# A change to a kernel

A Trainium2 kernel in raw Bass. Each change is traced through the code before it is run; then its result is given, and at the end why.

## The inputs

From the reference program:

~~~python
D_MODEL = 1024
BATCH = 1
SEQ = 512
DEPTH = 2
WINDOWS = (128, 512, 2048)
DILATIONS = (1, 4, 16)
N_GROUPS = 3
HEADS_PER_GROUP = 8
HEAD_DIM = 128
N_ATTN_HEADS = N_GROUPS * HEADS_PER_GROUP
ATTN_OUT_WIDTH = HEADS_PER_GROUP * HEAD_DIM
QKV_WIDTH = N_GROUPS * 3 * HEADS_PER_GROUP * HEAD_DIM
NUM_BUCKETS = 32
MAX_DISTANCE = 2048
LRU_WIDTH = D_MODEL
LRU_BLOCKS = 4
LRU_BLOCK_WIDTH = LRU_WIDTH // LRU_BLOCKS
LRU_CONV_WIDTH = 4
LRU_C = 8.0
D_FF = 3 * D_MODEL
FFN_CONV_WIDTH = 3
RMS_EPS = 1e-6
NEG_INF = -1e30
N_ATTN_LAYERS = (DEPTH + 1) // 2
N_LRU_LAYERS = DEPTH // 2
HEAD_DIM_2 = 64
Q_BLOCK = 128
ROPE_THETA = 10000.0
EPS = 1e-6
NSA_HEADS = 8
NSA_KV_GROUPS = 2
NSA_CMP_LEN = 32
NSA_CMP_STRIDE = 16
NSA_CMP_HIDDEN = 128
NSA_SEL_LEN = 64
NSA_SEL_TOPK = 16
NSA_WINDOW = 512
FORCE_SCORE = 1e9
NSA_WIDTH = NSA_HEADS * HEAD_DIM_2
NSA_KV_WIDTH = NSA_KV_GROUPS * HEAD_DIM_2
FOX_HEADS = 8
FOX_WIDTH = FOX_HEADS * HEAD_DIM_2
MEM_LEN = 256
MEM_HEADS = 4
N_BRANCH = 3
def setup_inputs(seed=0):
    out = dict(first_inputs(seed))
    for name, value in second_inputs(seed + 1).items():
        if name != "x":
            out[name + "_2"] = value
    return out
def setup_inputs(seed=0):
    import zlib
    import numpy as np
    out = dict(_drawn_inputs(seed))
    spreads = {}
    factors = {'lru_ga_b': 8.0,
     'lru_gx_b': 8.0,
     'mem_2': 2.729,
     'norm_g_2': 6.051,
     'mem_norm_g_2': 8.0,
     'nsa_q_norm_2': 8.0,
     'nsa_k_norm_2': 8.0,
     'cmp_pe_k_2': 8.0,
     'cmp_w1_k_2': 3.739,
     'cmp_w2_k_2': 3.663,
     'cmp_pe_v_2': 8.0,
     'fox_q_norm_2': 8.0,
     'fox_k_norm_2': 8.0,
     'mem_q_norm_2': 8.0,
     'mem_k_norm_2': 8.0}
    for name, (base, spread) in spreads.items():
        noise = np.random.default_rng([zlib.crc32(name.encode()), seed]).standard_normal(out[name].shape)
        drawn = base * np.exp(spread * noise) if base else spread * noise
        out[name] = __import__('jax').numpy.asarray(drawn.astype(out[name].dtype))
    for name, factor in factors.items():
        out[name] = (out[name] * factor).astype(out[name].dtype)
    return out
~~~

## The kernel

This version passes the check below. Parts that the changes do not touch are left out, as marked.

~~~python
from contextlib import ExitStack
import numpy as np
import concourse.bass as bass
from concourse import mybir
F32 = mybir.dt.float32
F32R = mybir.dt.float32r
BF16 = mybir.dt.bfloat16
I32 = mybir.dt.int32
ACT = mybir.ActivationFunctionType
ALU = mybir.AluOpType
AX_X = mybir.AxisListType.X
P = 128
T = 512
D = 1024
DC = D // P
TT = T // P
FC = 3 * D // P
NEG = -1.0e30
SLOTS = 3
EPS = 1e-6
HEADS = 8
GROUPS = 3
DIL = 4
BIAS_W = T + 2 * P
HD = 64
M = 256
MT = M // P
CMP_L, CMP_S = 32, 16
NC = T // CMP_S - 1
LAYER_COLS = 2 * DC + 9 + 2 * CMP_L + P + HD
C_NORM, C_MEMNORM, C_GAINS, C_PE, C_W2 = 0, DC, 2 * DC, 2 * DC + 9, 2 * DC + 9 + 2 * CMP_L
G_NSA_Q, G_CMP_K, G_SEL_K, G_WIN_K, G_FOX_Q, G_FOX_K, G_MEM_Q, G_MEM_K, G_FOX_BIAS = range(9)
K_COS, K_SIN, K_ROT, K_MASK, K_CMASK, K_HALF, K_SEL, K_PART = 0, T, 2 * T, 2 * T + P, 2 * T + 2 * P, 2 * T + 3 * P, 2 * T + 3 * P + 2, 2 * T + 3 * P + 10
CONST_COLS = K_PART + 3
F_ROW = 64
N_COLS = 8 * 8
class Signal:
    def __init__(self, sem):
        self.sem, self.n, self.value, self.counted, self.engine = sem, 0, {}, False, None
    def on(self, instruction, key=None, by=1):
        instruction.then_inc(self.sem, by)
        if not self.counted:
            assert self.engine in (None, instruction.name), "events of one semaphore come from one engine"
            self.engine = instruction.name
        self.n += by
        self.value[key] = self.n
        return self.sem, self.n
    def __getitem__(self, key):
        return self.sem, self.value[key] if self.counted else 1
class Signals:
    def __init__(self, nc, ctx):
        self.every = []
        def new(name):
            self.every.append(Signal(ctx.enter_context(nc.semaphore(name))))
            return self.every[-1]
        self.unit_loaded = [new(f"unit_loaded_{s}") for s in range(SLOTS)]
        self.gains_loaded, self.ident_loaded = new("gains_loaded"), new("ident_loaded")
        self.x_loaded = [new(f"x_loaded_{k}") for k in range(DC // 2)]
        self.lru_loaded, self.taps_loaded = new("lru_cols_loaded"), new("taps_loaded")
        self.bias_loaded = [new(f"bias_loaded_{s}") for s in range(2)]
        self.consts_loaded = new("consts_loaded")
        self.w1_loaded, self.mem_loaded = new("cmp_w1_loaded"), new("mem_loaded")
        self.out_stored = new("out_stored")
        self.unit_hi, self.unit_split = new("unit_hi_done"), new("unit_split")
        self.unit_multiplied = new("unit_multiplied")
        self.tokens_summed, self.factor_spread = new("tokens_summed"), new("factor_spread")
        self.logits_ready, self.turned = new("logits_ready"), new("turned")
        self.weighted, self.rows_turned = new("values_weighted"), new("rows_turned")
        self.rotated, self.compressed = new("rotated"), new("compressed")
        self.hi_done, self.squared = new("hi_done"), new("squared")
        self.wide_ready, self.bank_copied = new("factor_wide_ready"), new("bank_copied")
        self.exponentials, self.turned_out = new("exponentials_done"), new("turned_copied_out")
        self.rows_out, self.act_step = new("rows_copied_out"), new("function_applied")
        self.forget_biased = new("forget_biased")
        self.ones_set = new("ones_set")
        self.lo_done, self.factor_found = new("lo_done"), new("factor_found")
        self.evicted, self.residual_added = new("bank_evicted"), new("residual_added")
        self.squares_added, self.dve_step = new("squares_added"), new("vector_step_done")
        self.biased, self.maximum, self.normalized = new("logits_biased"), new("maximum_found"), new("rows_normalized")
        self.stored, self.roped = new("output_stored"), new("roped")
        self.prepared, self.gate_rows, self.short_turned_out = new("layer_prepared"), new("gate_rows_ready"), new("short_turned_copied_out")
class Counting:
    def __init__(self, name):
        self.name = name
    def op(self, *args, **kw):
        return self
    matmul = activation = dma_start = op
    tensor_tensor = scalar_tensor_tensor = tensor_scalar = tensor_copy = op
    tensor_tensor_scan = reduce_max = reciprocal = memset = op
    wait_ge = then_inc = op
class Area:
    def __init__(self, nc, at):
        self.nc, self.at = nc, at
    def take(self, name, shape, dt=F32):
        t = self.nc.alloc_sbuf_tensor_at(name, shape, dt, offset=self.at)
        size = 1
        for n in shape[1:]:
            size *= n
        self.at += -(-size * (2 if dt == BF16 else 4) // 32) * 32
        return t
class Factor:
    def __init__(self, area, name, n_tiles=TT, heads=False):
        self.by_token = area.take(f"{name}_by_token", [P, TT])
        self.wide = area.take(f"{name}_wide", [P, n_tiles * P])
        if heads:
            self.by_head = area.take(f"{name}_by_head", [P, 2 * TT])
            self.by_square = {h: area.take(f"{name}_square{h}", [P, h * TT]) for h in (1, 2)}
        self.tmp = [area.take(f"{name}_tmp{j}", [P, TT]) for j in range(2)]
class Norm:
    def __init__(self, name, src, gain, hi, lo, sq, r, n_tiles=TT, banks=(7, 6), heads=False):
        self.name, self.src, self.gain, self.hi, self.lo, self.sq, self.r = name, src, gain, hi, lo, sq, r
        self.n_tiles, self.n, self.banks, self.heads = n_tiles, n_tiles * P, banks, heads
        self.wide = r.wide[:, 0:n_tiles * P]
    def head_factor(self, heads):
        r, w = self.r, self.n_tiles * heads
        return (r.by_token if heads == 1 else r.by_head)[:, 0:w], r.by_square[heads][:, 0:w]
class Core:
    def __init__(self, nc, ctx, t):
        self.nc, self.t, self.s = nc, t, Signals(nc, ctx)
        self.bank = [ctx.enter_context(nc.psum_tensor(f"bank{b}", [P, T], F32)) for b in range(8)]
        a = Area(nc, 1152)
        self.w_raw = [a.take(f"w_raw{s}", [P, D]) for s in range(SLOTS)]
        self.w_hi = [a.take(f"w_hi{s}", [P, D], F32R) for s in range(SLOTS)]
        self.w_lo = [a.take(f"w_lo{s}", [P, D], F32R) for s in range(SLOTS)]
        self.x = a.take("x_res", [P, DC, T])
        self.narrow = [a.take(f"narrow{j}", [P, 8]) for j in range(3)]
        self.ident, self.ones = a.take("ident", [P, P]), a.take("ones", [P, P])
        self.gains = a.take("gains", [P, N_COLS])
        self.lru, self.taps = a.take("lru_cols", [P, 72]), a.take("taps", [P, 16 * FC])
        self.block_one(a.at)
        self.block_two(a.at)
        self.u = 0
    def block_one(self, at):
        a = Area(self.nc, at)
        self.rate = a.take("log_a_rate", [P, DC])
        self.hi, self.lo = a.take("in_hi", [P, DC, T], F32R), a.take("in_lo", [P, DC, T], F32R)
        self.y, self.acc = a.take("out_y", [P, DC, T]), a.take("out_squares", [P, T])
        self.sq = [a.take(f"square{j}", [P, T]) for j in range(2)]
        self.r = Factor(a, "factor")
        stage = a.at
        a = Area(self.nc, stage)
        self.oh, self.ol = a.take("attn_o_hi", [P, DC, T], F32R), a.take("attn_o_lo", [P, DC, T], F32R)
        self.decay = [a.take(f"decay_work{j}", [P, DC]) for j in range(4)]
        self.q = [[a.take(f"q{s}{g}", [P, DIL, P]) for g in range(GROUPS)] for s in range(2)]
        self.k = [[a.take(f"k{s}{g}", [P, DIL, P]) for g in range(GROUPS)] for s in range(2)]
        self.v = [[a.take(f"v{s}{g}", [P, TT, P]) for g in range(GROUPS)] for s in range(2)]
        self.vt = [a.take(f"vt{g}", [P, DIL, P]) for g in range(GROUPS)]
        self.bias = [a.take(f"bias{s}", [P, DIL * T + 2 * P]) for s in range(2)]
        self.logit = [a.take(f"logit{s}", [P, BIAS_W]) for s in range(2)]
        self.pt = [a.take(f"pt{s}", [P, BIAS_W]) for s in range(2)]
        self.stat = [a.take(f"stat{s}", [P, 4]) for s in range(2)]
        a = Area(self.nc, stage)
        self.hid_hi, self.hid_lo = a.take("ffn_hidden_hi", [P, FC, T], F32R), a.take("ffn_hidden_lo", [P, FC, T], F32R)
        self.cg = [a.take(f"ffn_g{j}", [P, T]) for j in range(2)]
        self.cv = [a.take(f"ffn_v{j}", [P, T]) for j in range(2)]
        self.raw = [a.take(f"ffn_raw{j}", [P, T]) for j in range(2)]
        a = Area(self.nc, stage)
        self.xb = a.take("xb", [P, DC, T])
        self.sh, self.sl = a.take("split_hi", [P, DC, T], F32R), a.take("split_lo", [P, DC, T], F32R)
        self.ga, self.gx, self.th = (a.take(n, [P, DC, T]) for n in ("gate_a", "gate_x", "tanh_sqrt_h"))
        self.lru_t = [a.take(f"lru_t{j}", [P, T]) for j in range(2)]
        self.lru_raw = [a.take(f"lru_raw{j}", [P, T]) for j in range(2)]
    def block_two(self, at):
        right = Area(self.nc, 220608)
        self.maskb, self.identb = right.take("mask_bf", [P, 2 * P], BF16), right.take("ident_bf", [P, P], BF16)
        self.cols = right.take("both_layers_cols", [P, 2, LAYER_COLS])
        self.kk = right.take("consts", [P, CONST_COLS])
        a = Area(self.nc, at)
        a.at += -(-LAYER_COLS * 4 // 32) * 32
        self.zh, self.zl = a.take("z_hi", [P, DC, T], F32R), a.take("z_lo", [P, DC, T], F32R)
        self.zr = Factor(a, "z_factor", heads=True)
        self.o_all = a.take("o_all", [P, 12, T])
        flat = self.o_all[:, :, :].rearrange("p a b -> p (a b)")
        self.w1 = flat[:, 0:CMP_L * P]
        self.xw = flat[:, CMP_L * P:CMP_L * (P + 2 * NC)].rearrange("p (l n) -> p l n", l=CMP_L)
        inner = a.at
        self.nsa_q, self.mem_q = a.take("nsa_q", [P, 4, T]), a.take("mem_q", [P, 4, T])
        self.sel_k, self.win_k = a.take("sel_k", [P, T]), a.take("win_k", [P, T])
        self.sel_v, self.win_v = a.take("sel_v", [P, TT, P]), a.take("win_v", [P, TT, P])
        self.mem_k, self.mem_v = a.take("mem_k", [P, 4, M]), a.take("mem_v", [P, MT, T])
        self.cmp_k, self.cmp_v = a.take("cmp_k", [P, NC]), a.take("cmp_v", [NC, P])
        self.gate = a.take("gate_rows", [P, TT, 32])
        self.fox_base, self.fox_rhs = a.take("fox_base", [P, T], BF16), a.take("fox_rhs", [P, T], BF16)
        work = a.at
        self.ep_sq = [a.take(f"ep_sq{j}", [P, T]) for j in range(2)]
        self.ep_vt = [a.take(f"ep_vt{j}", [P, T]) for j in range(2)]
        self.ep_rope = [a.take(f"ep_rope{j}", [P, T]) for j in range(2)]
        self.ep_nar = [[a.take(f"ep_nar{s}{j}", [P, 2 * TT]) for j in range(3)] for s in range(2)]
        self.ep_wide = [a.take(f"ep_wide{j}", [P, T]) for j in range(2)]
        self.kc = [a.take(n, [P, T]) for n in ("cmp_src_k", "cmp_src_v")]
        self.gs, self.fr = a.take("gate_cols", [P, T]), a.take("forget", [P, T])
        self.fw = [a.take(f"forget_work{j}", [P, T]) for j in range(3)]
        self.mem_sq = [a.take(f"mem_square{j}", [P, M]) for j in range(2)]
        self.mem_r = Factor(a, "mem_factor", MT, heads=True)
        self.hid = a.take("cmp_hidden", [P, 2 * NC])
        self.parts = [a.take(f"fox_part{j}", [P, T], BF16) for j in range(3)]
        self.cmp_sq = a.take("cmp_squares", [P, NC])
        self.cmp_nar = [a.take(f"cmp_nar{j}", [NC, 2]) for j in range(3)]
        self.cmp_wide = a.take("cmp_wide", [NC, P])
        a = Area(self.nc, 196032)
        self.ml, self.mh, self.mem = a.take("mem_lo", [P, DC, M], F32R), a.take("mem_hi", [P, DC, M], F32R), a.take("mem_in", [P, DC, M])
        a = Area(self.nc, 196032)
        self.fox_v, self.fox_k, self.fox_q = (a.take(n, [P, 4, T]) for n in ("fox_v", "fox_k", "fox_q"))
        a = Area(self.nc, work)
        self.at_p = [a.take(f"at_p{j}", [P, T]) for j in range(3)]
        self.at_pt = [a.take(f"at_pt{j}", [P, T]) for j in range(3)]
        self.at_st = [a.take(f"at_st{j}", [P, 6]) for j in range(6)]
        self.nq = [a.take(f"nsa_q_half{j}", [P, T]) for j in range(2)]
        self.fq = [a.take(f"fox_q_half{j}", [P, T]) for j in range(2)]
        self.fb = [a.take(f"fox_base_head{j}", [P, T], BF16) for j in range(2)]
        self.o_rows = [a.take(f"o_rows{j}", [P, TT, P]) for j in range(3)]
        a = Area(self.nc, inner)
        self.zoh, self.zol = a.take("oz_hi", [P, 12, T], F32R), a.take("oz_lo", [P, 12, T], F32R)
        late = a.at
        self.silu = [a.take(f"silu{j}", [P, T]) for j in range(3)]
        a = Area(self.nc, late)
        self.uh, self.ul = a.take("u_hi", [P, DC, T], F32R), a.take("u_lo", [P, DC, T], F32R)
    def gain(self, kind, layer):
        k = (kind * 2 + layer) * DC
        return self.gains[:, k:k + DC]
    def norms(self):
        return {
            "attn": Norm("attn", self.x, self.gain(0, 0), self.hi, self.lo, self.sq, self.r),
            "ffn0": Norm("ffn0", self.x, self.gain(2, 0), self.hi, self.lo, self.cg, self.r),
            "lru": Norm("lru", self.x, self.gain(0, 1), self.hi, self.lo, self.lru_t, self.r),
            "ffn1": Norm("ffn1", self.x, self.gain(2, 1), self.hi, self.lo, self.cg, self.r),
        }
    def layer_norm(self, layer):
        return Norm(("z", layer), self.x, self.cols[:, layer, C_NORM:C_NORM + DC], self.zh, self.zl, self.ep_sq, self.zr, heads=True)
    def memory_norm(self, layer):
        return Norm(("mem", layer), self.mem, self.cols[:, layer, C_MEMNORM:C_MEMNORM + DC], self.mh, self.ml, self.mem_sq, self.mem_r,
                    MT, banks=(4, 4), heads=True)
KINDS = [("v", 0), ("v", 1), ("v", 2), ("q", 0), ("k", 0), ("q", 1), ("k", 1), ("q", 2), ("k", 2)]
def unit_order():
    out = [("qkv", 9 * h + j) for h in range(HEADS) for j in range(9)]
    out += [("attn_out", n) for n in range(DC)]
    for layer in range(2):
        if layer:
            out += [("lru_in", n) for n in range(DC)] + [("lru_gates", b) for b in range(4)]
            out += [("lru_gb", n) for n in range(DC)] + [("lru_out", n) for n in range(DC)]
        out += [("up", layer, n, half) for n in range(FC) for half in range(2)]
        out += [("down", layer, n, q) for n in range(DC) for q in range(3)]
    for layer in range(2):
        out += [("z", layer, m) for m in range(35)]
        out += [("silu", layer, n) for n in range(12)]
        for i in range(4):
            out += [("merge", layer, i, j) for j in range(6)] + [("branch", layer, i, br) for br in range(3)]
        out += [("w_out", layer, n) for n in range(DC)]
    return out
def pe_unit(pe, c, key, jobs):
    assert c.order[c.u] == key, (c.order[c.u], key)
    hi, lo = c.w_hi[c.u % SLOTS], c.w_lo[c.u % SLOTS]
    pe.wait_ge(*c.s.unit_split[c.u])
    for out, tiles, start, stop in jobs:
        for n, (tile, rh, rl) in enumerate(tiles):
            w = slice(tile * P, tile * P + P)
            pe.matmul(out, hi[:, w], rh, start=start and n == 0, stop=False)
            pe.matmul(out, hi[:, w], rl, start=False, stop=False)
            last = pe.matmul(out, lo[:, w], rh, start=False, stop=stop and n == len(tiles) - 1)
    pe_unit_done(c, key, last)
def pe_unit_done(c, key, last):
    _, value = c.s.unit_multiplied.on(last, c.u)
    c.s.unit_multiplied.value[key] = value
    c.u += 1
def pe_project(pe, c, key, out, hi, lo, k0=0, start=True, stop=True):
    pe_unit(pe, c, key, [(out, [(k, hi[:, k0 + k, :], lo[:, k0 + k, :]) for k in range(DC)], start, stop)])
def pe_together(pe, c, keys, outs, hi, lo, ready):
    first = c.u
    assert c.order[first:first + len(keys)] == keys
    for k in range(DC):
        if ready(k):
            pe.wait_ge(*ready(k))
        w = slice(k * P, k * P + P)
        for u, out in enumerate(outs):
            if k == 0:
                pe.wait_ge(*c.s.unit_split[first + u])
            wh, wl = c.w_hi[(first + u) % SLOTS], c.w_lo[(first + u) % SLOTS]
            pe.matmul(out, wh[:, w], hi[:, k, :], start=k == 0, stop=False)
            pe.matmul(out, wh[:, w], lo[:, k, :], start=False, stop=False)
            last = pe.matmul(out, wl[:, w], hi[:, k, :], start=False, stop=k == DC - 1)
            if k == DC - 1:
                pe_unit_done(c, keys[u], last)
        yield
def pe_sum_tokens(pe, c, bank, sq, n_tiles, first, last, key):
    for t in range(n_tiles):
        m = pe.matmul(bank[:, t:t + 1], sq[:, t * P:t * P + P], c.ones[:, 0:1], start=first and t == 0, stop=last, skip_group_check=True)
    c.s.tokens_summed.on(m, key)
def pe_spread(pe, c, bank, r, n_tiles, key):
    for t in range(n_tiles):
        m = pe.matmul(bank[:, t * P:t * P + P], r[:, t:t + 1].to_broadcast([P, P]), c.ident[:, :], is_transpose=True)
    c.s.factor_spread.on(m, key)
def pe_norm_sum(pe, c, z, k):
    pe.wait_ge(*c.s.squared[z.name, k])
    pe_sum_tokens(pe, c, c.bank[z.banks[0]], z.sq[k % 2], z.n_tiles, k == 0, k == DC - 1, (z.name, k))
def pe_norm_spread(pe, c, z):
    pe.wait_ge(*c.s.factor_found[z.name])
    pe_spread(pe, c, c.bank[z.banks[1]], z.r.by_token, z.n_tiles, z.name)
def pe_norm_start(pe, c, z, keys):
    pieces = pe_together(pe, c, keys[0:2], [c.bank[0][:, :], c.bank[1][:, :]], z.hi, z.lo, lambda k: c.s.lo_done[z.name, k])
    for k in range(DC):
        next(pieces)
        pe_norm_sum(pe, c, z, k)
    for _ in pieces:
        pass
    pe_project(pe, c, keys[2], c.bank[2][:, :], z.hi, z.lo)
    pe_norm_spread(pe, c, z)
    pe.wait_ge(*c.s.wide_ready[z.name])
def pe_post_begin(pe, c, name):
    pe.wait_ge(*c.s.squares_added[name, DC - 1])
    pe.wait_ge(*c.s.bank_copied[name, DC - 1])
    pe_sum_tokens(pe, c, c.bank[7], c.acc, TT, True, True, ("post", name))
    pe.wait_ge(*c.s.factor_found["post", name])
    pe_spread(pe, c, c.bank[6], c.narrow[0], TT, ("post", name))
def act_norm_chunk(act, c, z, k):
    c.s.hi_done.on(act.activation(z.hi[:, k, :], z.src[:, k, :], ACT.Copy, scale=z.gain[:, k:k + 1]), (z.name, k))
    if k >= 2:
        act.wait_ge(*c.s.tokens_summed[z.name, k - 2])
    c.s.squared.on(act.activation(z.sq[k % 2][:, 0:z.n], z.src[:, k, :], ACT.Square), (z.name, k))
def act_norm_wide(act, c, z):
    act.wait_ge(*c.s.factor_spread[z.name])
    c.s.wide_ready.on(act.activation(z.wide, c.bank[z.banks[1]][:, 0:z.n], ACT.Copy), z.name)
def dve_norm_chunk(dve, c, z, k):
    dve.wait_ge(*c.s.hi_done[z.name, k])
    c.s.lo_done.on(dve.scalar_tensor_tensor(z.lo[:, k, :], z.src[:, k, :], z.gain[:, k:k + 1], z.hi[:, k, :].bitcast(F32),
                                            ALU.mult, ALU.subtract), (z.name, k))
def dve_rsqrt(dve, c, r, ss, tmp, scale, factor=None):
    m, a = tmp
    step = c.s.dve_step
    if factor is None:
        d = step.on(dve.tensor_scalar(m, ss, scale, EPS, ALU.mult, ALU.add))
    else:
        d = step.on(dve.scalar_tensor_tensor(m, ss, scale, factor[1], ALU.mult, ALU.mult))
        dve.wait_ge(*d)
        d = step.on(dve.tensor_scalar(m, m, EPS, None, ALU.add))
    dve.wait_ge(*d)
    d = step.on(dve.tensor_scalar(a.bitcast(I32), m.bitcast(I32), 1, None, ALU.logical_shift_right))
    dve.wait_ge(*d)
    d = step.on(dve.tensor_scalar(r.bitcast(I32), a.bitcast(I32), -1.0, float(0x5F3759DF), ALU.mult, ALU.add))
    for turn in range(3):
        dve.wait_ge(*d)
        d = step.on(dve.tensor_tensor(a, r, r, ALU.mult))
        dve.wait_ge(*d)
        d = step.on(dve.scalar_tensor_tensor(a, a, -0.5, m, ALU.mult, ALU.mult))
        dve.wait_ge(*d)
        last = dve.scalar_tensor_tensor(r, a, 1.5, r, ALU.add, ALU.mult)
        if turn < 2 or factor is not None:
            d = step.on(last)
    if factor is not None:
        dve.wait_ge(*d)
        last = dve.tensor_tensor(r, r, factor[0], ALU.mult)
    return last
def dve_norm_factor(dve, c, z):
    dve.wait_ge(*c.s.tokens_summed[z.name, DC - 1])
    n, r = z.n_tiles, z.r
    found = dve_rsqrt(dve, c, r.by_token[:, 0:n], c.bank[z.banks[0]][:, 0:n], [a[:, 0:n] for a in r.tmp], 1.0 / D)
    c.s.factor_found.on(found, z.name)
def dve_norm_heads(dve, c, z):
    n, r = z.n_tiles, z.r
    dve.wait_ge(*c.s.factor_found[z.name])
    c.s.dve_step.on(dve.tensor_tensor(r.by_square[1][:, 0:n], r.by_token[:, 0:n], r.by_token[:, 0:n], ALU.mult))
    d = c.s.dve_step.on(dve.tensor_copy(r.by_head[:, 0:2 * n].rearrange("p (t h) -> p t h", h=2), r.by_token[:, 0:n].unsqueeze(2).to_broadcast([P, n, 2])))
    dve.wait_ge(*d)
    c.s.prepared.on(dve.tensor_tensor(r.by_square[2][:, 0:2 * n], r.by_head[:, 0:2 * n], r.by_head[:, 0:2 * n], ALU.mult), z.name)
def dve_post_begin(dve, c, name, gain):
    dve.wait_ge(*c.s.tokens_summed["post", name])
    r, m, a = [b[:, 0:TT] for b in c.narrow]
    c.s.factor_found.on(dve_rsqrt(dve, c, r, c.bank[7][:, 0:TT], (m, a), 1.0 / D), ("post", name))
    dve.wait_ge(*c.s.factor_spread["post", name])
    dve_post_scale(dve, c, name, gain, 0)
def dve_post_scale(dve, c, name, gain, k):
    c.s.dve_step.on(dve.scalar_tensor_tensor(c.sq[k % 2][:, :], c.y[:, k, :], gain[:, k:k + 1], c.bank[6][:, :], ALU.mult, ALU.mult), (name, k))
def dve_post_chunk(dve, c, name, gain, k):
    if k + 1 < DC:
        if k >= 1:
            dve.wait_ge(*c.s.residual_added[name, k - 1])
        dve_post_scale(dve, c, name, gain, k + 1)
    dve.wait_ge(*c.s.dve_step[name, k])
    c.s.residual_added.on(dve.tensor_tensor(c.x[:, k, :], c.x[:, k, :], c.sq[k % 2][:, :], ALU.add), (name, k))
def act_norm_start(act, c, z, came):
    for k in range(DC):
        act.wait_ge(*came(k))
        act_norm_chunk(act, c, z, k)
    act_norm_wide(act, c, z)
def dve_norm_start(dve, c, z, post=None, gain=None):
    if post:
        dve_post_begin(dve, c, post, gain)
    for k in range(DC + 1):
        if post and k < DC:
            dve_post_chunk(dve, c, post, gain, k)
        if k >= 1:
            dve_norm_chunk(dve, c, z, k - 1)
    dve_norm_factor(dve, c, z)
    if z.heads:
        dve_norm_heads(dve, c, z)
    dve.wait_ge(*c.s.wide_ready[z.name])
def pe_out(pe, c, name, keys, hi, lo, banks, pieces=1, ready=None, begun=0):
    for n in range(begun, DC):
        if n >= len(banks):
            pe.wait_ge(*c.s.bank_copied[name, n - len(banks)])
        for q in range(pieces):
            if ready and n == begun and ready(q):
                pe.wait_ge(*ready(q))
            pe_project(pe, c, keys[n * pieces + q], c.bank[banks[n % len(banks)]][:, :], hi, lo, q * DC, q == 0, q == pieces - 1)
def act_out(act, c, name, keys, banks, pieces=1):
    for n in range(DC):
        b = c.bank[banks[n % len(banks)]]
        act.wait_ge(*c.s.unit_multiplied[keys[n * pieces + pieces - 1]])
        if n >= 2:
            act.wait_ge(*c.s.squares_added[name, n - 2])
        c.s.squared.on(act.activation(c.sq[n % 2][:, :], b[:, :], ACT.Square), (name, n))
        c.s.bank_copied.on(act.activation(c.y[:, n, :], b[:, :], ACT.Copy), (name, n))
def dve_out(dve, c, name):
    d = c.s.dve_step.on(dve.memset(c.acc[:, :], 0.0))
    for n in range(DC):
        dve.wait_ge(*d)
        dve.wait_ge(*c.s.squared[name, n])
        d = c.s.squares_added.on(dve.tensor_tensor(c.acc[:, :], c.acc[:, :], c.sq[n % 2][:, :], ALU.add), (name, n))
def residues(ap):
    return ap.rearrange("p (u r) -> p r u", r=DIL)
def in_order(ap, kind, g):
    return ap.rearrange("p (a b) -> p a b", a=TT) if g == 0 and kind != "q" else residues(ap)
def pe_logits_one(pe, c, a, r):
    s = a % 2
    pe.wait_ge(*(c.s.biased[a, r - 1] if r else c.s.evicted["qkv", 9 * a + 8]))
    q, k = c.q[s], c.k[s]
    pe.matmul(c.bank[3][:, :], q[0][:, r, :], k[0][:, :, :].rearrange("p a b -> p (a b)"), start=True, stop=True)
    pe.matmul(c.bank[4][:, 0:P], q[1][:, r, :], k[1][:, r, :], start=True, stop=True)
    c.s.logits_ready.on(pe.matmul(c.bank[4][:, P:2 * P], q[2][:, r, :], k[2][:, r, :], start=True, stop=True), (a, r))
# ... lines 429 to 441 left out
def pe_values_one(pe, c, a, r):
    s = a % 2
    pe.wait_ge(*c.s.turned_out["act", a, r])
    pe.wait_ge(*c.s.short_turned_out["attn", a, r])
    if r == 0 and a:
        pe.wait_ge(*c.s.stored["attn", a - 1])
    rows = [c.v[s][0][:, j, :] for j in range(TT)] + [c.v[s][1][:, r, :], c.v[s][2][:, r, :]]
    for j, vj in enumerate(rows):
        m = pe.matmul(c.bank[7][:, r * P:r * P + P], vj, c.pt[r % 2][:, j * P:j * P + P], start=j == 0, stop=j == 5)
    c.s.weighted.on(m, (a, r))
# ... lines 452 to 496 left out
def act_turned_out_one(act, c, a, r):
    act.wait_ge(*c.s.turned[a, r])
    if r >= 2 or a:
        act.wait_ge(*c.s.weighted[(a, r - 2) if r >= 2 else (a - 1, r + 2)])
    c.s.turned_out.on(act.activation(c.pt[r % 2][:, 0:T], c.bank[5][:, :], ACT.Copy), ("act", a, r))
def act_exp_one(act, c, a, r):
    w, st = c.logit[r % 2], c.stat[r % 2]
    act.wait_ge(*c.s.maximum[a, r])
    c.s.exponentials.on(act.activation(w[:, :], w[:, :], ACT.Exp, bias=st[:, 1:2], accum_out=st[:, 2:3]), (a, r))
def act_finish_one(act, c, a):
    act.wait_ge(*c.s.weighted[a, DIL - 1])
    c.s.hi_done.on(act.activation(c.oh[:, a, :].rearrange("p (u r) -> p u r", r=DIL), c.bank[7][:, :].rearrange("p (r u) -> p u r", r=DIL), ACT.Copy),
                   ("attn_o", a))
# ... lines 510 to 559 left out
def dve_turned_out_one(dve, c, a, r):
    dve.wait_ge(*c.s.turned[a, r])
    if r >= 2 or a:
        dve.wait_ge(*c.s.weighted[(a, r - 2) if r >= 2 else (a - 1, r + 2)])
    c.s.short_turned_out.on(dve.tensor_copy(c.pt[r % 2][:, T:BIAS_W], c.bank[6][:, 0:2 * P]), ("attn", a, r))
def dve_finish_one(dve, c, a):
    dve.wait_ge(*c.s.hi_done["attn_o", a])
    c.s.stored.on(dve.tensor_tensor(c.ol[:, a, :].rearrange("p (u r) -> p u r", r=DIL), c.bank[7][:, :].rearrange("p (r u) -> p u r", r=DIL),
                                    c.oh[:, a, :].bitcast(F32).rearrange("p (u r) -> p u r", r=DIL), ALU.subtract), ("attn", a))
# ... lines 569 to 605 left out
def act_log_sigmoid(act, c, e, v, name):
    d = c.s.act_step.on(act.activation(e, v, ACT.Abs))
    act.wait_ge(*d)
    c.s.act_step.on(act.activation(e, e, ACT.Exp, scale=-1.0), name)
def dve_log_sigmoid(dve, c, out, v, w, name, key):
    e, z2, p = w
    step = c.s.dve_step
# ... lines 613 to 640 left out
def dve_decay(dve, c):
    dve.wait_ge(*c.s.lru_loaded["all"])
    lam, *w = c.decay
    c.s.prepared.on(dve.tensor_copy(lam[:, :], c.lru[:, :].rearrange("p (n k) -> p k n", k=8)[:, 7, 0:DC]), "decay")
    yield from dve_log_sigmoid(dve, c, c.rate[:, :], lam[:, :], [a[:, :] for a in w], "decay", "decay")
    dve.wait_ge(*c.s.dve_step["decay"])
    c.s.prepared.on(dve.tensor_scalar(c.rate[:, :], c.rate[:, :], 8.0, None, ALU.mult), "rate")
# ... lines 648 to 657 left out
    def ready(q):
        return c.s.lo_done["hid", layer, FC - 1 if q == 2 else FC - 7] if q in (0, 2) else None
# ... lines 660 to 720 left out
def act_lru_parts(act, c, n):
    act.wait_ge(*c.s.dve_step["conv", n, 3])
    c.s.hi_done.on(act.activation(c.sh[:, n, :], c.xb[:, n, :], ACT.Copy), ("lru", n, "conv"))
def act_lru(act, c, z, post):
# ... lines 725 to 731 left out
    act_lru_parts(act, c, DC - 1)
    cols = c.lru[:, 0:64].rearrange("p (n k) -> p k n", k=8)
    for b in range(4):
        banks = [c.bank[4 * ((b + 1) % 2) + q] for q in range(4)]
        act.wait_ge(*c.s.unit_multiplied["lru_gates", b])
        for n in range(2):
            ch = 2 * b + n
            act.activation(c.ga[:, ch, :], banks[n][:, :], ACT.Sigmoid, bias=cols[:, 5, ch:ch + 1])
            e = act.activation(c.gx[:, ch, :], banks[2 + n][:, :], ACT.Sigmoid, bias=cols[:, 6, ch:ch + 1])
            d = c.s.act_step.on(e, ("gate_x", ch))
        c.s.act_step.value["gate", b] = d[1]
# ... lines 743 to 759 left out
def dve_lru_parts(dve, c, n):
    dve.wait_ge(*c.s.hi_done["lru", n, "conv"])
    c.s.lo_done.on(dve.tensor_tensor(c.sl[:, n, :], c.xb[:, n, :], c.sh[:, n, :].bitcast(F32), ALU.subtract), ("lru", n, "conv"))
def dve_lru_gb(dve, c, z, ch):
    dve.wait_ge(*c.s.unit_multiplied["lru_gb", ch])
    c.s.evicted.on(dve.tensor_tensor(c.xb[:, ch, :], c.bank[ch][:, :], z.wide, ALU.mult), ("lru_gb", ch))
def dve_lru(dve, c, z, post, post_gain):
    dve_norm_start(dve, c, z, post, post_gain)
    step = c.s.dve_step
# ... lines 769 to 812 left out
    def __init__(self, m, kind, dst, gain=None, rope=False, heads=2, memory=False):
        self.m, self.kind, self.dst, self.gain, self.rope, self.heads, self.memory = m, kind, dst, gain, rope, heads, memory
        self.n = M if memory else T
        self.tiles = self.n // P
        self.turn = 0
# ... lines 818 to 837 left out
def later(every, m):
    def of(i):
        return every[i] if 0 <= i < len(every) else None
    if of(m - 4) and of(m - 4).rope:
        yield "rope", of(m - 4)
    if of(m - 3) and of(m - 3).kind == "norm":
        yield "spread", of(m - 3)
    if of(m - 1) and of(m - 1).kind != "value":
        yield {"norm": "sums", "rows": "turn", "gates": "gates", "key": "rope"}[of(m - 1).kind], of(m - 1)
def layer_begins(c, layer):
    return c.s.residual_added["w_out", layer - 1, DC - 1] if layer else c.s.prepared["layer", 0]
def same_turn(every, s, back, heads=None):
    for x in every:
        if x.kind == s.kind and x.turn == s.turn - back and heads in (None, x.heads):
            return x
    return None
def last_wide(every, s):
    found = [x for x in every if x.kind == "norm" and x.heads == 2 and x.turn < s.turn and x.turn % 2 == s.turn % 2]
    return found[-1] if found else None
def pe_projections(pe, c, layer):
    z, zm, every = c.layer_norm(layer), c.memory_norm(layer), slots(c)
    compressed, memory = pe_compressed(pe, c, layer), pe_memory(pe, c, zm)
# ... lines 860 to 879 left out
def pe_later(pe, c, layer, what, s, every):
    if what == "sums":
        pe.wait_ge(*c.s.squared["ep", layer, s.m])
        if c.free[7]:
            pe.wait_ge(*c.free[7])
        rhs = c.kk[:, K_HALF:K_HALF + 2] if s.heads == 2 else c.ones[:, 0:1]
        for t in range(s.tiles):
            m = pe.matmul(c.bank[7][:, t * s.heads:(t + 1) * s.heads], c.ep_sq[s.turn % 2][:, t * P:t * P + P], rhs,
# ... lines 888 to 901 left out
    elif what == "rope":
        pe.wait_ge(*(c.s.stored["ep", layer, s.m] if s.kind == "norm" else c.s.evicted["z", layer, s.m]))
        if c.free[5]:
            pe.wait_ge(*c.free[5])
        c.s.rotated.on(pe.matmul(c.bank[5][:, :], c.kk[:, K_ROT:K_ROT + P], s.dst, start=True, stop=True), (layer, s.m))
        c.free[5] = c.s.dve_step["rot", layer, s.m]
    elif what == "turn":
# ... lines 909 to 922 left out
    compressed, memory = act_compressed(act, c, layer), act_memory(act, c, zm)
# ... lines 924 to 940 left out
def act_epilogue(act, c, layer, s, every):
# ... lines 942 to 948 left out
    elif s.kind == "gates":
        act.wait_ge(*c.s.evicted["z", layer, s.m])
        c.s.act_step.on(act.activation(c.gs[0:32, :], c.gs[0:32, :], ACT.Sigmoid), ("gates", layer))
        bias = c.cols[F_ROW:P, layer, C_GAINS + G_FOX_BIAS:C_GAINS + G_FOX_BIAS + 1]
        c.s.forget_biased.on(act.activation(c.fr[F_ROW:P, :], c.fr[F_ROW:P, :], ACT.Identity, bias=bias), layer)
def dve_projections(dve, c, layer):
    z, zm, every = c.layer_norm(layer), c.memory_norm(layer), slots(c)
    compressed, memory, forget = dve_compressed(dve, c, layer), dve_memory(dve, c, layer, zm), dve_forget(dve, c, layer)
# ... lines 957 to 997 left out
def dve_later(dve, c, layer, what, s, every, z):
# ... lines 999 to 1009 left out
    elif what == "spread":
        dve.wait_ge(*c.s.factor_spread["ep", layer, s.m])
        dve.wait_ge(*c.s.bank_copied["z", layer, s.m])
        gain = c.cols[:, layer, C_GAINS + s.gain:C_GAINS + s.gain + 1]
        c.s.stored.on(dve.scalar_tensor_tensor(s.dst, s.dst, gain, c.bank[6][:, 0:s.n], ALU.mult, ALU.mult), ("ep", layer, s.m))
    elif what == "rope":
        dve.wait_ge(*c.s.rotated[layer, s.m])
        if s.kind == "norm":
            dve.wait_ge(*c.s.roped[layer, 0 if s.turn == 0 else same_turn(every, s, 1).m])
        c.s.dve_step.on(dve.tensor_tensor(c.ep_rope[0][:, :], s.dst, c.kk[:, K_COS:K_COS + T], ALU.mult))
        d = c.s.dve_step.on(dve.tensor_tensor(c.ep_rope[1][:, :], c.bank[5][:, :], c.kk[:, K_SIN:K_SIN + T], ALU.mult), ("rot", layer, s.m))
        dve.wait_ge(*d)
        c.s.roped.on(dve.tensor_tensor(s.dst, c.ep_rope[0][:, :], c.ep_rope[1][:, :], ALU.add), (layer, s.m))
# ... lines 1023 to 1025 left out
def dve_widen(dve, c, wide, r, tokens, tiles, key):
    out = wide[0:tokens, 0:tiles * P].rearrange("p (h d) -> p h d", d=HD)
    c.s.prepared.on(dve.tensor_copy(out, r.unsqueeze(2).to_broadcast([tokens, 2 * tiles, HD])), key)
def pe_memory(pe, c, z):
    yield
    yield
    for k in range(1, DC):
        pe_norm_sum(pe, c, z, k - 1)
        yield
    pe_norm_sum(pe, c, z, DC - 1)
    yield
    yield
    pe_norm_spread(pe, c, z)
    c.free[4] = c.s.wide_ready[z.name]
def act_memory(act, c, z):
    _, layer = z.name
    c.s.mem_loaded.on(act.dma_start(c.mem[:, :, :].rearrange("p a b -> p (a b)"), c.t["mem"]), layer, 16)
    yield
    act.wait_ge(*c.s.mem_loaded[layer])
    for k in range(DC):
        act_norm_chunk(act, c, z, k)
        yield
    yield
    yield
    act_norm_wide(act, c, z)
# ... lines 1051 to 1063 left out
def pe_compress(pe, c, layer, which):
    yield
    b = c.bank[3]
    pe.wait_ge(*c.s.prepared["xw", layer, which])
    pe.wait_ge(*c.s.w1_loaded[layer, which])
    pe.wait_ge(*c.free[3])
    for l in range(CMP_L):
        m = pe.matmul(b[:, 0:2 * NC], c.w1[:, l * P:l * P + P], c.xw[:, l, :], start=l == 0, stop=l == CMP_L - 1)
    c.s.compressed.on(m, (layer, which))
    yield
def pe_compressed(pe, c, layer):
    cb, w2 = c.bank[3], c.cols[:, layer, C_W2:C_W2 + P + HD]
    yield from pe_compress(pe, c, layer, 0)
    pe.wait_ge(*c.s.act_step["cmp", layer, 0])
# ... lines 1078 to 1080 left out
    if c.free[7]:
        pe.wait_ge(*c.free[7])
    c.s.tokens_summed.on(pe.matmul(c.bank[7][0:NC, 0:2], c.cmp_sq[:, :], c.kk[:, K_HALF:K_HALF + 2], start=True, stop=True), ("cmp", layer))
    c.free[7] = c.s.factor_found["cmp", layer]
    c.free[3] = c.s.squared["cmp", layer]
# ... lines 1086 to 1097 left out
def act_compress(act, c, layer, which):
    yield
    act.wait_ge(*c.s.compressed[layer, which])
    if which:
        act.wait_ge(*c.s.compressed[layer, "keys"])
    c.s.act_step.on(act.activation(c.hid[:, :], c.bank[3][:, 0:2 * NC], ACT.Silu), ("cmp", layer, which))
    yield
# ... lines 1105 to 1120 left out
def dve_compress(dve, c, layer, which):
# ... lines 1122 to 1127 left out
    for g in range(2):
        rows = slice(g * HD, (g + 1) * HD)
        for half in range(2):
            x = c.kc[which][rows, half * CMP_S:half * CMP_S + NC * CMP_S].rearrange("p (n l) -> p l n", l=CMP_S)
            e = c.cols[rows, layer, pe_col + half * CMP_S:pe_col + (half + 1) * CMP_S].unsqueeze(2).to_broadcast([HD, CMP_S, NC])
            m = dve.tensor_tensor(c.xw[rows, half * CMP_S:(half + 1) * CMP_S, g * NC:(g + 1) * NC], x, e, ALU.add)
    c.s.prepared.on(m, ("xw", layer, which))
    yield
    yield
def dve_compressed(dve, c, layer):
# ... lines 1138 to 1146 left out
    dve.wait_ge(*c.s.squared["cmp", layer])
    gain = c.cols[:, layer, C_GAINS + G_CMP_K:C_GAINS + G_CMP_K + 1]
    c.s.stored.on(dve.scalar_tensor_tensor(c.cmp_k[:, :], c.cmp_k[:, :], gain, c.bank[6][:, 0:NC], ALU.mult, ALU.mult), ("cmp", layer))
    yield from dve_compress(dve, c, layer, 1)
def dve_forget(dve, c, layer):
    k, w, parts, step = c.kk, c.fw, c.parts, c.s.dve_step
    lo, hi, top = slice(F_ROW, P), slice(F_ROW + 32, P), slice(F_ROW, F_ROW + 32)
    raw, rest, acc = c.fr, w[1], w[2]
# ... lines 1155 to 1185 left out
    def __init__(self, layer, n, i, j, kind):
        self.layer, self.n, self.i, self.j, self.kind = layer, n, i, j, kind
        self.q, self.keys, self.scale, self.width = slice(i * P, i * P + P), (i + 1) * P, HD ** -0.5, HD
        self.which = {"cmp": 0, "sel": 1, "win": 2}.get(kind)
        if kind == "cmp":
            self.keys = NC
        if kind == "mem":
            self.keys, self.scale, self.width = M, P ** -0.5, P
        self.rows, self.tiles = min(self.keys, P), (self.keys + P - 1) // P
        self.index = self.t = None
def tasks_of(layer, n):
    def tile(i):
        out = [Task(layer, n, i, j, kind) for j in range(2) for kind in ("cmp", "sel", "win")]
        return out + [Task(layer, n, i, j, "fox") for j in range(2)] + [Task(layer, n, i, 0, "mem")]
    out = []
    for a, b in ((0, 3), (1, 2)):
        for pair in zip(tile(a), tile(b)):
            out += pair
    for index, t in enumerate(out):
        t.index, t.t = index, (layer * 4 + n) * len(out) + index
    return out
def values_of(c, t):
    n, j = t.n, t.j
    if t.kind == "cmp":
        return [c.cmp_v[:, j * HD:(j + 1) * HD]]
    if t.kind == "mem":
        return [c.mem_v[:, s, n * P:(n + 1) * P] for s in range(MT)]
    if t.kind == "fox":
        return [c.fox_v[:, s, n * P + j * HD:n * P + (j + 1) * HD] for s in range(t.i + 1)]
    return [(c.sel_v if t.kind == "sel" else c.win_v)[:, s, j * HD:(j + 1) * HD] for s in range(t.i + 1)]
# ... lines 1216 to 1257 left out
def pe_turn(pe, c, t):
    b, p = c.bank[3 + t.index % 2], c.at_p[t.index % 3]
    pe.wait_ge(*c.s.exponentials[t.t])
    if t.index >= 2:
        pe.wait_ge(*c.s.turned_out[t.t - 2])
    elif t.index == 0 and t.n:
        pe.wait_ge(*c.s.rows_out["back", t.layer, t.n - 1, 1])
    for s in range(t.tiles):
        m = pe.matmul(b[0:t.rows, s * P:s * P + P], p[:, s * P:s * P + t.rows], c.ident[:, :], is_transpose=True)
    c.s.turned.on(m, t.t)
def pe_output(pe, c, t):
    o, pt, values = c.bank[5 + t.index % 2][:, 0:t.width], c.at_pt[t.index % 3], values_of(c, t)
    pe.wait_ge(*c.s.turned_out[t.t])
    if t.index >= 2:
        pe.wait_ge(*c.s.stored[t.t - 2])
    for s, v in enumerate(values):
        m = pe.matmul(o, pt[0:t.rows, s * P:s * P + P], v, start=s == 0, stop=s == len(values) - 1)
    c.s.weighted.on(m, t.t)
# ... lines 1276 to 1304 left out
def dve_attend(dve, c, layer):
    step = c.s.dve_step
# ... lines 1307 to 1312 left out
    for n in range(4):
# ... lines 1314 to 1318 left out
        for j in range(2):
            d = dve.tensor_scalar(c.fb[j][:, :], c.fox_base[:, :], c.kk[:, K_SEL + 2 * n + j:K_SEL + 2 * n + j + 1], None, ALU.mult)
        c.s.prepared.on(d, ("staged", layer, n))
        for now in range(len(tasks) + 5):
# ... lines 1323 to 1350 left out
def dve_store(dve, c, t):
    st, o = c.at_st[t.index % 6], c.bank[5 + t.index % 2][:, 0:t.width]
    out = c.o_rows[{"fox": 1, "mem": 2}.get(t.kind, 0)][:, t.i, t.j * HD:t.j * HD + t.width]
    factor = st[:, 4:5] if t.which is None else st[:, 5:6]
    dve.wait_ge(*c.s.weighted[t.t])
    dve.wait_ge(*c.s.dve_step["factor", t.t])
    if t.kind in ("sel", "win"):
        dve.wait_ge(*c.s.stored[t.t - 2])
        m = dve.scalar_tensor_tensor(out, o, factor, out, ALU.mult, ALU.add)
    else:
        m = dve.tensor_scalar(out, o, factor, None, ALU.mult)
    c.s.stored.on(m, t.t)
def pe_silu(pe, c, layer):
    z = c.layer_norm(layer)
    for n in range(12):
        if n >= 3:
            pe.wait_ge(*c.s.evicted["silu", layer, n - 3])
        pe_project(pe, c, ("silu", layer, n), c.bank[n % 3][:, :], z.hi, z.lo)
def act_silu(act, c, layer):
    for n in range(12):
        s = c.silu[n % 3]
        act.wait_ge(*c.s.evicted["silu", layer, n])
        c.s.act_step.on(act.activation(s[:, :], s[:, :], ACT.Silu), ("silu", layer, n))
        act.wait_ge(*c.s.dve_step["silu", layer, n])
        c.s.hi_done.on(act.activation(c.zoh[:, n, :], s[:, :], ACT.Copy), ("silu", layer, n))
# ... lines 1376 to 1409 left out
    def ready(k):
        return c.s.lo_done["merge", layer, 2, 1] if k == 0 else c.s.lo_done["merge", layer, 3, 1] if k == DC - 2 else None
# ... lines 1412 to 1418 left out
def act_merge(act, c, layer):
    g = [c.o_all[:, j, :] for j in range(6)]
    for i in range(4):
        for j in range(6):
            act.wait_ge(*c.s.evicted["merge", layer, i, j])
            c.s.act_step.on(act.activation(g[j], g[j], ACT.Sigmoid), ("merge", layer, i, j))
        for e in range(2):
            act.wait_ge(*c.s.dve_step["sum", layer, i, e])
            c.s.hi_done.on(act.activation(c.uh[:, 2 * i + e, :], g[3 * e], ACT.Copy), ("merge", layer, i, e))
def dve_merge(dve, c, layer):
    z, g, step = c.layer_norm(layer), [c.o_all[:, j, :] for j in range(6)], c.s.dve_step
# ... lines 1430 to 1468 left out
def act_program(act, c):
# ... lines 1470 to 1483 left out
    act.wait_ge(*c.s.squares_added[("down", 1), DC - 1])
    c.s.consts_loaded.on(act.dma_start(c.kk[:, :], t["consts"]), "consts", 16)
    for layer in range(2):
        c.s.consts_loaded.on(act.dma_start(c.cols[:, layer, :], t["layer_cols"][layer]), ("cols", layer), 16)
    for layer in range(2):
        act_projections(act, c, layer)
# ... lines 1490 to 1495 left out
def dve_program(dve, c):
# ... lines 1497 to 1506 left out
    for k in range(DC):
        dve_post_chunk(dve, c, ("down", 1), c.gain(3, 1), k)
    dve.wait_ge(*c.s.consts_loaded["cols", 1])
    dve.wait_ge(*c.s.residual_added[("down", 1), DC - 1])
    dve.tensor_copy(c.identb[:, :], c.ident[:, :])
    c.s.prepared.on(dve.tensor_copy(c.maskb[:, :], c.kk[:, K_MASK:K_MASK + 2 * P]), ("layer", 0))
    for layer in range(2):
        dve_projections(dve, c, layer)
# ... lines 1515 to 1517 left out
def pool_program(pool, c):
    for u in range(len(c.order)):
        s = u % SLOTS
        pool.wait_ge(*c.s.unit_loaded[s][u])
        if u >= SLOTS:
            pool.wait_ge(*c.s.unit_multiplied[u - SLOTS])
        d = c.s.unit_hi.on(pool.tensor_scalar(c.w_hi[s][:, :], c.w_raw[s][:, :], 1.0, 0.0, ALU.mult, ALU.add))
        pool.wait_ge(*d)
        c.s.unit_split.on(pool.tensor_tensor(c.w_lo[s][:, :], c.w_raw[s][:, :], c.w_hi[s][:, :].bitcast(F32), ALU.subtract), u)
def sp_program(sp, c):
    for u in range(len(c.order)):
        s = u % SLOTS
        if u >= SLOTS:
            sp.wait_ge(*c.s.unit_split[u - SLOTS])
        c.s.unit_loaded[s].on(sp.dma_start(c.w_raw[s][:, :], c.t["units"][u]), u, 16)
def build(nc, t, out):
    with ExitStack() as ctx:
        c = Core(nc, ctx, {**t, "out": out})
        c.order = unit_order()
        counting = [Counting(name) for name in ("SyncE", "GpSimd", "TensorE", "ScalarE", "VectorE")]
        for engines in (counting, [nc.sync, nc.gpsimd, nc.tensor, nc.scalar, nc.vector]):
            for program, engine in zip((sp_program, pool_program, pe_program, act_program, dve_program), engines):
                program(engine, c)
            for signal in c.s.every:
                signal.counted, signal.n = True, 0
            c.u = 0
def _bucket(dist):
    half = 16
    d = np.maximum(dist, 1).astype(np.float64)
    large = half + (np.log(d / half) / np.log(2048 / half) * half).astype(np.int32)
    return np.where(dist < half, dist, np.minimum(large, 31)).astype(np.int32)
def _bias_rows(rel_bias):
    u = np.arange(P)
    out = np.empty((HEADS, P, DIL * T + 2 * P), np.float32)
    def put(lo, m, valid, dil, g):
        rows = rel_bias[_bucket(np.clip(m, 0, P) * dil)]
        for h in range(HEADS):
            out[h, :, lo:lo + m.shape[1]] = np.where(valid, rows[:, :, g * HEADS + h], np.float32(NEG))
    for r in range(DIL):
        m = (DIL * u + r)[:, None] - np.arange(T)[None, :]
# ... lines 1558 to 1562 left out
def _cols(v):
    return np.ascontiguousarray(v.reshape(-1, P).T)
def _units(w):
    k, n = w.shape
    w = w.reshape(k // D, DC, P, n // P, P)
    return w.transpose(3, 0, 2, 1, 4).reshape(n // P * (k // D), P, D)
def _feature_major(x):
    return np.ascontiguousarray(x.T.reshape(DC, P, x.shape[0]).transpose(1, 0, 2).reshape(P, -1))
def _layout_one(i):
    f = {k: np.asarray(v) for k, v in i.items()}
# ... lines 1573 to 1576 left out
    def ffn(layer):
        up = _units(f["ffn_w_up"][layer])
        return [up.reshape(2, FC, P, D).transpose(1, 0, 2, 3).reshape(2 * FC, P, D), _units(f["ffn_w_down"][layer])]
# ... lines 1580 to 1600 left out
def _layout_two(i):
    f = {k[:-2]: np.asarray(v) for k, v in i.items() if k.endswith("_2")}
    pair = np.concatenate([np.r_[n * HD:(n + 1) * HD, (n + 4) * HD:(n + 5) * HD] for n in range(4)])
    zero = np.zeros((D, 8), np.float32)
    parts, cols, w1 = [], [], []
    for layer in range(2):
        w = f["w_in"][layer]
# ... lines 1608 to 1626 left out
        one = [two(f["nsa_q_norm"][layer]), *[two(f["nsa_k_norm"][layer][j]) for j in range(3)], two(f["fox_q_norm"][layer]),
               two(f["fox_k_norm"][layer]), f["mem_q_norm"][layer], f["mem_k_norm"][layer], fb]
        cols.append(np.concatenate([
            _cols(f["norm_g"][layer]), _cols(f["mem_norm_g"][layer]), np.stack(one, axis=1),
            two(f["cmp_pe_k"][layer].T), two(f["cmp_pe_v"][layer].T),
# ... lines 1632 to 1654 left out
    part = np.stack([inside & (p % 32 // 8 == j) for j in range(3)], axis=1)
    consts = np.concatenate([np.cos(ang), np.sin(ang), rot, mask, cmask.reshape(P, P), halves, sel, part], axis=1)
    return parts, {
        "mem": _feature_major(f["mem"][0]), "layer_cols": np.stack(cols), "cmp_w1": np.stack(w1),
        "consts": consts.astype(np.float32),
    }
def _layout(inputs):
    one, a = _layout_one(inputs)
    two, b = _layout_two(inputs)
    return {**a, **b, "units": np.concatenate(one + two)}
def kernel(**inputs):
    import concourse.bacc as bacc
    from concourse.bass_utils import run_bass_kernel_spmd
    arrays = _layout(inputs)
    nc = bacc.Bacc("TRN2", target_bir_lowering=False, num_devices=1, dynamic_dma_scratch_size=1024)
    t = {n: nc.dram_tensor("in_" + n, a.shape, mybir.dt.from_np(a.dtype), kind="ExternalInput").ap() for n, a in arrays.items()}
    out = nc.dram_tensor("out", (P, DC * T), F32, kind="ExternalOutput").ap()
    build(nc, t, out)
    r = run_bass_kernel_spmd(nc, [{"in_" + n: a for n, a in arrays.items()}], core_ids=[0])
    y = r.results[0]["out"].reshape(P, DC, T)
    return np.ascontiguousarray(y.transpose(2, 1, 0).reshape(1, T, D))
~~~

## The check

Each version is built for the chip and then run in the instruction-level simulator with its race detector on. The run must end, and the outputs must be finite and agree with the reference within bounds. A version can fail by a data race, a semaphore race, a deadlock, NaN or inf, wrong values, a read of memory that it has not written, or a refusal by the build. The simulator fills memory that was never written with NaN and refuses most reads of bytes that still belong to an earlier tile.

## Change 1, to the kernel above

~~~diff
--- before.py
+++ after.py
@@ -92,11 +92,13 @@
     def __init__(self, nc, at):
         self.nc, self.at = nc, at
     def take(self, name, shape, dt=F32):
-        t = self.nc.alloc_sbuf_tensor_at(name, shape, dt, offset=self.at)
-        size = 1
+        size = 2 if dt == BF16 else 4
         for n in shape[1:]:
             size *= n
-        self.at += -(-size * (2 if dt == BF16 else 4) // 32) * 32
+        step = 512 if size >= 512 else 32
+        self.at = -(-self.at // step) * step
+        t = self.nc.alloc_sbuf_tensor_at(name, shape, dt, offset=self.at)
+        self.at += -(-size // 32) * 32
         return t
 class Factor:
     def __init__(self, area, name, n_tiles=TT, heads=False):
@@ -161,12 +163,11 @@
         self.lru_t = [a.take(f"lru_t{j}", [P, T]) for j in range(2)]
         self.lru_raw = [a.take(f"lru_raw{j}", [P, T]) for j in range(2)]
     def block_two(self, at):
-        right = Area(self.nc, 220608)
+        right = Area(self.nc, 219648)
+        self.kk = right.take("consts", [P, CONST_COLS])
+        self.cols = right.take("both_layers_cols", [P, 2, LAYER_COLS])
         self.maskb, self.identb = right.take("mask_bf", [P, 2 * P], BF16), right.take("ident_bf", [P, P], BF16)
-        self.cols = right.take("both_layers_cols", [P, 2, LAYER_COLS])
-        self.kk = right.take("consts", [P, CONST_COLS])
         a = Area(self.nc, at)
-        a.at += -(-LAYER_COLS * 4 // 32) * 32
         self.zh, self.zl = a.take("z_hi", [P, DC, T], F32R), a.take("z_lo", [P, DC, T], F32R)
         self.zr = Factor(a, "z_factor", heads=True)
         self.o_all = a.take("o_all", [P, 12, T])
@@ -197,9 +198,9 @@
         self.cmp_sq = a.take("cmp_squares", [P, NC])
         self.cmp_nar = [a.take(f"cmp_nar{j}", [NC, 2]) for j in range(3)]
         self.cmp_wide = a.take("cmp_wide", [NC, P])
-        a = Area(self.nc, 196032)
+        a = Area(self.nc, 194560)
         self.ml, self.mh, self.mem = a.take("mem_lo", [P, DC, M], F32R), a.take("mem_hi", [P, DC, M], F32R), a.take("mem_in", [P, DC, M])
-        a = Area(self.nc, 196032)
+        a = Area(self.nc, 194560)
         self.fox_v, self.fox_k, self.fox_q = (a.take(n, [P, 4, T]) for n in ("fox_v", "fox_k", "fox_q"))
         a = Area(self.nc, work)
         self.at_p = [a.take(f"at_p{j}", [P, T]) for j in range(3)]
~~~

### Trace

1. The diff, in order.
- `Area.take`: `size` becomes bytes and includes the dtype. A start is rounded up to 512 when `size >= 512`, else to 32, and `at` then advances by the size rounded to 32. Every SBUF address moves.
- `block_two`, `right`: 220608 becomes 219648, and the order becomes `kk`, `cols`, `maskb`, `identb`. The skip of `LAYER_COLS * 4` before `zh` is gone.
- `block_two`, memory and fox areas: both bases go from 196032 to 194560. They hold `ml`, `mh`, `mem` and `fox_v`, `fox_k`, `fox_q`.
- Banks, semaphores, shapes and instructions are untouched.

2. Common area. From 1152 the first `w_raw` goes to 1536, and nine tiles of 4096 end at 38400. `x` ends at 54784 and the three `narrow` at 54880. `ident` rounds to 55296 and ends at 55808; `ones` ends at 56320, `gains` at 56576, `lru` at 56864. `taps` (1536 B) starts at 57344 and ends at 58880, so both blocks start at 58880.

3. Block one. `rate` ends at 58912, `hi` starts at 59392 and ends at 75776, `lo` at 92160, `y` at 108544, `acc` at 110592, `sq` at 114688. The factor takes `by_token` to 114720, `wide` 115200..117248, and `tmp` to 117312, which is `stage`.
- Attention: `oh` 117760..134144, `ol` to 150528, `decay` to 150656. `q` runs 151040..163328, `k` to 175616, `v` to 187904, `vt` to 194048. `bias` ends at 212480, `logit` at 218624, `pt` at 224768, `stat` at 224832.
- FFN: `hid_hi` 117760..166912, `hid_lo` to 216064, `cg` to 220160, `cv` to 224256, `raw` to 228352.
- LRU: six tiles of 16384 end at 216064 and the four small ones at 224256.
The Trainium skill (SBUF page) gives 224 KiB active per partition, 229376 B. The top is 228352, so space holds.

4. Right area. `CONST_COLS` = 1024 + 384 + 10 + 3 = 1421, or 5684 B, rounded to 5696. `kk` is 219648..225344. `cols` is 2 × 281 × 4 = 2248 B, rounded to 2272, at 225792..228064. `maskb` is exactly 512 B, at 228352..228864, and `identb` (256 B) ends at 229120. This is below 229376, so an out-of-space refusal is not expected.

5. Can `kk` now land on live FFN bytes? It overlaps `cg[1]`, `cv` and the start of `raw`. The load follows `act.wait_ge(*c.s.squares_added[("down", 1), DC - 1])`, after the last down projection, whose input is the hidden tile written from those buffers. `hid_lo` ends at 216064, below `kk`. The later post step uses `y`, `sq`, `narrow` and bank 6, none in this range. Closed by that wait.

6. Is the removed skip needed? It placed nothing in the printed code: `cols` is allocated in `right`. `zh` now starts at 58880, over `rate` and block one's `hi`. Layer 0 is gated by `prepared["layer", 0]`, which `dve_program` sets after `residual_added[("down", 1), DC - 1]`. Some call sites are left out, but `layer_begins` returns exactly that event. The common tiles end at 58880, so no permanent tile is under `zh`.

7. Left part of block two. `zh` ends at 75264 and `zl` at 91648; `by_token` ends at 91680. `zr.wide` is 92160..94208, and the small factor tiles end at 94368. `o_all` is 94720..119296, so `inner` = 119296.
`nsa_q` and `mem_q` end at 135680, `sel_k` and `win_k` at 139776, `sel_v` and `win_v` at 143872, `mem_k` and `mem_v` at 152064, `cmp_k` at 152192. `cmp_v` is 152576..153088, `gate` ends at 153600, the two fox bf16 tiles at 155648. `work` = 155648.

8. From `work`: `ep_sq`, `ep_vt`, `ep_rope` end at 167936 and six `ep_nar` at 168128. `ep_wide` is 168448..172544. `kc` ends at 176640, `gs` and `fr` at 180736, `fw` at 186880, `mem_sq` at 188928. `mem_r` takes `by_token` to 188960, `wide` 189440..190464, and the rest to 190624. `hid` ends at 190880. `parts` are 190976..194048, `cmp_sq` ends at 194176, the three `cmp_nar` at 194272. `cmp_wide` is `[NC, P]` fp32, 512 B, rounding up to 194560..195072.

9. The next area starts at 194560, so `ml` is 194560..202752 and `fox_v` starts there too. `cmp_wide` occupies bytes 0..511 of both on partitions 0..30: `ml[0:31, 0, 0:128]` and `fox_v[0:31, 0, 0:128]`. Is the overlap real? 195072 + 24576 = 219648 is exactly the base of `right`, whereas from 194560 the area ends at 219136 and leaves 512 B unused. In the old layout `cmp_wide` ended at 192544, well below 196032. The overlap is new.

10. Are the lifetimes disjoint? `act_memory` issues its load before its first yield, then makes one chunk per turn. `dve_norm_chunk` writes `z.lo[:, 0, :]` once `hi_done` for chunk 0 arrives. `pe_memory` yields through eight sums and the spread, so `ml` chunk 0 must survive about a dozen turns and then serve the memory key and value projections.
The compression generators are created beside the memory ones. They use bank 3 while memory uses bank 4, and they have about two yields per compress before the key factor. `dve_widen` fills a wide tile with per-token factors through `prepared`. Its call for `cmp_wide` and the turn on which each generator starts are left out, so exact turns cannot be set down. The yields of the side-by-side generators point to the widening falling after `ml` chunk 0 is written and before its projections.

11. What would that produce? The residual (input times gain minus its rounded part) would be replaced by reciprocal-root factors on 31 features and 128 memory tokens. The projection adds `hi[:, w], rl`, so finite but much larger terms enter `mem_k` and `mem_v`. If PE takes the widened tile through its `prepared` event before reading `ml`, the accesses are ordered and the result is wrong rather than racing. If the widening came later, `fox_v` tile 0 would be at risk instead. Only a slot in the gap between the last `ml` read and the first `fox_v` write would be harmless.

12. Other areas. `fox_q` and `mem` end at 219136, below `kk`. The `at_*` tiles: six rows end at 167936, six 32 B stats at 168128, `nq` and `fq` 168448..176640, `fb` to 178688, `o_rows` to 184832. `zoh` and `zol` run from 119296 to 168448, `silu` to 174592, `uh` and `ul` to 201216. That last pair reaches over `fox_v`, which is dead after attention. These close.

13. Forecast. Space, the constants and the dropped skip hold. The one fault is the 512-byte overlap of `cmp_wide` with `ml` and `fox_v`. The likeliest first failure is finite wrong values through the memory branch. A race report is second, depending on unseen waits, and a pass needs the lifetimes to miss each other.

Verdict before the run: it gives wrong values (chance of passing: 12 in 100).

### Result

The version read memory that it had not written, or went out of bounds.

~~~text
RuntimeError: Attempt to read data for sbuf tensor mem_lo_197 (id: 154) accessed memory that's potentially conflicting with
  - cmp_wide_196 (line 100, 
~~~

## Trying a fix

Step 9 found this fault: the message's `mem_lo` is `ml` at base 194560, and its `cmp_wide` is the tile at 194560..195072. The message is cut after line 100, the allocation in `take`. Both bases must clear 195072, which also spares `fox_v`.

~~~diff
--- before.py
+++ after.py
@@ -199,7 +199,7 @@
         self.cmp_nar = [a.take(f"cmp_nar{j}", [NC, 2]) for j in range(3)]
         self.cmp_wide = a.take("cmp_wide", [NC, P])
-        a = Area(self.nc, 194560)
+        a = Area(self.nc, 195072)
         self.ml, self.mh, self.mem = a.take("mem_lo", [P, DC, M], F32R), a.take("mem_hi", [P, DC, M], F32R), a.take("mem_in", [P, DC, M])
-        a = Area(self.nc, 194560)
+        a = Area(self.nc, 195072)
         self.fox_v, self.fox_k, self.fox_q = (a.take(n, [P, 4, T]) for n in ("fox_v", "fox_k", "fox_q"))
         a = Area(self.nc, work)
~~~

195072 is 381 times 512, so `take` adds no padding. Three tiles of 8192 B end at 219648, exactly the base of `right`, and `cmp_wide` ends where `ml` and `fox_v` begin. The alignment to 512 stays. The mended area has no spare byte on either side, but the ranges only touch. The remaining risk is a second overlap across phases, hidden until now, most likely in the reuse of FFN bytes by `kk` and `mem`; the printed wait appears to cover it. Chance of passing: 90 in 100.

The patched version passed the check.

The run confirms that starting the memory and fox areas after `cmp_wide` ends is enough; the patched version was not run on a chip. It cures the fault, keeps the 512-byte alignment and gives up the 512 unused bytes below `kk`. "Both bases must clear 195072" is too strong: `cmp_wide` could have moved instead, and `fox_v` was never tried alone at the old base. No other printed place needs mending.

## Why change 1 failed

The check's rule decides: most reads of bytes that another tile has taken over are refused, and this one was. Before the change, 3488 free bytes lay between the last tile of the work area and the fixed base; the new rounding and the lowered base together used them up. The call that widens into `cmp_wide` and the lines that project from `ml` are left out, so the order of the two is inferred; the message itself names both tiles. A chip has no such refusal. In the likely order it would use widened factors as the memory's low part and give wrong `mem_k` and `mem_v` (not run).

The trace in hindsight. Steps 8 and 9 found the true cause, and a recount gives the same 194560..195072. The forecast failed at step 11, "the accesses are ordered and the result is wrong rather than racing", which step 13 repeats. That step weighed wrong values against a race and never asked what the simulator does when one tile is read after another tile has written its bytes.

The printed check answers this: it "refuses most reads of bytes that still belong to an earlier tile". `ml` and `cmp_wide` come from separate `alloc_sbuf_tensor_at` calls at shared addresses, so the first clobbered read, even a well ordered one, stops the run before any output can be compared. The lifetime argument in step 10 already led to that read.

Step 11 also says that only the gap between the last `ml` read and the first `fox_v` write would be harmless. A `cmp_wide` written and read entirely before `ml` chunk 0 is written would be harmless too. The space totals in steps 2 to 4, 7, 8 and 12 hold, and the patched version, which moves nothing but the two bases, passed.

To carry over. When an allocator's rounding changes and later areas sit at fixed addresses, add up each area in bytes to its last tile against the next base. If a live tile is overwritten through another tile's name and then read, expect this simulator to refuse most such reads before any value comparison.
